# A change to a kernel

A Trainium2 kernel in Tile for eight cores. Each change is traced through the code before it is run; then its result is given, and at the end why.

## The inputs

From the reference program:

~~~python
D_MODEL = 1024
BATCH = 1
SEQ = 1024
DEPTH = 1
N_MIXERS = 2
N_LAYERS_A = (DEPTH + N_MIXERS - 1) // N_MIXERS
N_LAYERS_B = DEPTH // N_MIXERS
N_META = 16
D_RNN = D_MODEL
N_LRU_BLOCKS = 4
LRU_BLOCK = D_RNN // N_LRU_BLOCKS
CONV_WIDTH = 4
LRU_C = 8.0
HEAD_DIM = 64
N_Q_HEADS = D_MODEL // HEAD_DIM
N_KV_HEADS = 4
Q_PER_KV = N_Q_HEADS // N_KV_HEADS
WINDOW = 128
QKV_WIDTH = (N_Q_HEADS + 2 * N_KV_HEADS) * HEAD_DIM
N_BUCKETS = 32
MAX_EXACT = N_BUCKETS // 2
MAX_DISTANCE = WINDOW
N_EXPERTS = 64
TOP_K = 8
N_GROUPS = 8
TOPK_GROUPS = 4
D_EXPERT = 256
D_SHARED = 256
ROUTED_SCALE = 2.5
EXPERT_BLOCK = 256
ALPHA = (2 * DEPTH) ** 0.25
BETA = (8 * DEPTH) ** -0.25
LN_EPS = 1e-5
kernel_name = "hybrid_rglru_swa_sink_moe_deepnorm"
_drawn_inputs = setup_float32
def setup_float32(seed: int = 0) -> dict:
    key = jax.random.key(0)
    ks = jax.random.split(key, 24)
    f32 = jnp.float32
    nrm = lambda k, s, sc: jax.random.normal(k, s, f32) * sc
    u = jax.random.uniform(ks[8], (N_LAYERS_A, D_RNN), f32, minval=0.9, maxval=0.999)
    s8 = u ** (1.0 / LRU_C)
    a_param = jnp.log(s8) - jnp.log1p(-s8)
    return {
        "x": nrm(ks[0], (BATCH, SEQ, D_MODEL), 1.0),
        "meta_tokens": nrm(ks[1], (N_META, D_MODEL), 1.0),
        "rg_w_in": nrm(ks[2], (N_LAYERS_A, D_MODEL, 2 * D_RNN), D_MODEL ** -0.5),
        "rg_b_in": nrm(ks[3], (N_LAYERS_A, 2 * D_RNN), 0.01),
        "rg_conv_w": nrm(ks[4], (N_LAYERS_A, CONV_WIDTH, D_RNN), CONV_WIDTH ** -0.5),
        "rg_conv_b": nrm(ks[5], (N_LAYERS_A, D_RNN), 0.01),
        "rg_w_gates": nrm(ks[6], (N_LAYERS_A, N_LRU_BLOCKS, LRU_BLOCK, 2 * LRU_BLOCK), LRU_BLOCK ** -0.5),
        "rg_b_gates": nrm(ks[7], (N_LAYERS_A, N_LRU_BLOCKS, 2 * LRU_BLOCK), 0.01),
        "rg_a_param": a_param,
        "rg_w_out": nrm(ks[9], (N_LAYERS_A, D_RNN, D_MODEL), D_RNN ** -0.5 * BETA),
        "attn_w_qkv": nrm(ks[10], (N_LAYERS_B, D_MODEL, QKV_WIDTH), D_MODEL ** -0.5),
        "attn_sinks": nrm(ks[11], (N_LAYERS_B, N_Q_HEADS), 1.0),
        "attn_w_o": nrm(ks[12], (N_LAYERS_B, N_Q_HEADS * HEAD_DIM, D_MODEL), (N_Q_HEADS * HEAD_DIM) ** -0.5 * BETA),
        "rel_bias_table": nrm(ks[13], (N_BUCKETS, N_Q_HEADS), 0.5),
        "ln_gain": 1.0 + nrm(ks[14], (DEPTH, 2, D_MODEL), 0.02),
        "ln_bias": nrm(ks[15], (DEPTH, 2, D_MODEL), 0.02),
        "router_w": nrm(ks[16], (DEPTH, D_MODEL, N_EXPERTS), D_MODEL ** -0.5),
        "router_bias": nrm(ks[17], (DEPTH, N_EXPERTS), 0.01),
        "expert_w_gu": nrm(ks[18], (DEPTH, N_EXPERTS, D_MODEL, 2 * D_EXPERT), D_MODEL ** -0.5),
        "expert_w_down": nrm(ks[19], (DEPTH, N_EXPERTS, D_EXPERT, D_MODEL), D_EXPERT ** -0.5 * BETA),
        "shared_w_gu": nrm(ks[20], (DEPTH, D_MODEL, 2 * D_SHARED), D_MODEL ** -0.5),
        "shared_w_down": nrm(ks[21], (DEPTH, D_SHARED, D_MODEL), D_SHARED ** -0.5 * BETA),
    }
def setup_float32(seed=0):
    import zlib
    import numpy as np
    out = dict(_drawn_inputs(seed))
    spreads = {}
    factors = {'rg_b_gates': 16.76}
    for name, (base, spread) in spreads.items():
        noise = np.random.default_rng([zlib.crc32(name.encode()), seed]).standard_normal(out[name].shape)
        drawn = base * np.exp(spread * noise) if base else spread * noise
        out[name] = __import__('jax').numpy.asarray(drawn.astype(out[name].dtype))
    for name, factor in factors.items():
        out[name] = (out[name] * factor).astype(out[name].dtype)
    return out
def setup_inputs():
    return {k: jnp.asarray(v).astype(jnp.bfloat16) for k, v in setup_float32(0).items()}
~~~

## The kernel

This version passes the check below. Parts that the changes do not touch are left out, as marked.

~~~python
import concourse.bass as bass
from concourse.ap import dram_disjoint_views
from concourse import mybir
F16 = mybir.dt.float16
F32 = mybir.dt.float32
BF = mybir.dt.bfloat16
I32 = mybir.dt.int32
AF = mybir.ActivationFunctionType
OP = mybir.AluOpType
AX = mybir.AxisListType
P = 128
D = 1024
KD = 8
NC = 8
META = 16
PRE = 16
HALF = 512
L = PRE + HALF
NOIDX = 2000.0
EL = 8
FE = 256
ALPHA = 2.0 ** 0.25
EPS = 1e-5
CMAIN = 128
COV = 32
CAP = CMAIN + COV
CH = 400
# ... lines 28 to 42 left out
def kernel(tc, ins, outs):
# ... lines 44 to 46 left out
    bulk = []
    NOSYNC = mybir.DependencyInfo(mybir.DependencyClass.NoSync, mybir.DependencyReason.SCHED_ONLY)
    def after(b, a):
        tc.add_manual_dep(b.ins, a.ins.name, NOSYNC, reason="engine order")
    class Ordered:
# ... lines 52 to 61 stand in the diff
                return i_
            return call
    PE, DV, AC, GP = Ordered(nc.tensor), Ordered(nc.vector), Ordered(nc.scalar), Ordered(nc.gpsimd)
    def bulk_dma(o, i, window=4, gate=None):
        ins_ = nc.sync.dma_start(out=o, in_=i)
        if gate is not None:
            tc.add_manual_dep(ins_.ins, gate.ins.name, SYNC, reason="bulk gate")
        bulk.append(ins_)
        if len(bulk) > window:
            tc.add_manual_dep(ins_.ins, bulk[-1 - window].ins.name, SYNC, reason="bulk window")
        return ins_
    with (
        tc.tile_pool(name="const", bufs=1) as cp,
        tc.tile_pool(name="wts", bufs=1) as wp,
        tc.tile_pool(name="dram", bufs=1, space=bass.MemoryType.DRAM) as dr,
        tc.tile_pool(name="ps", bufs=1, space=bass.MemoryType.PSUM) as pp,
    ):
        def bank(shape, tag, dt=F32):
            return pp.tile(shape, dt, name="bank_" + tag, tag=tag, bufs=BANKS[tag])
        zero = cp.tile([P, D], BF, name="zero")
        nc.vector.memset(zero[:, 0:512], 0.0)
        nc.gpsimd.memset(zero[:, 512:], 0.0)
        iota_i = cp.tile([P, CAP], I32, name="iota_i")
# ... lines 85 to 87 left out
        iota1 = cp.tile([P, CAP], F16, name="iota1")
        nc.vector.tensor_scalar(out=iota1[:], in0=iota_i[:], scalar1=1.0, scalar2=None, op0=OP.add)
        iota = cp.tile([P, CAP], F16, name="iota")
        nc.vector.tensor_copy(iota[:], iota_i[:])
        pidx = cp.tile([P, 1], F32, name="pidx")
        nc.vector.tensor_copy(pidx[:], pidx_i[:])
        ident = cp.tile([P, P], BF, name="ident")
# ... lines 95 to 97 left out
        half1 = cp.tile([P, 2], F32, name="half1")
        h1all = dr.tile([1024, D], BF, name="h1all")
        acc = dr.tile([1024, D], BF, name="acc")
        hown = cp.tile([P, D], BF, name="hown")
        h1b = cp.tile([P, D], BF, name="h1b")
        lnp = cp.tile([P, 4, D], BF, name="lnp")
        rb = cp.tile([P, 64], BF, name="rb")
        rw = cp.tile([P, KD, 64], BF, name="rw")
        wout = wp.tile([P, KD, D], BF, name="wout", tag="wo")
        dn = [wp.tile([P, 2, D], BF, name=f"dn{e}") for e in range(EL)]
# ... lines 108 to 112 left out
        lrow = cp.tile([1, 2, D], BF, name="lrow")
        brow = cp.tile([1, 2, D], BF, name="brow")
# ... lines 115 to 120 left out
        rwf = cp.tile([P, KD, 64], F32, name="rwf")
        G = cp.tile([P, KD, 64], F32, name="G")
        SC = cp.tile([P, 2, 64], F32, name="SC")
        onesf = cp.tile([P, P], F32, name="onesf")
# ... lines 125 to 128 left out
        prm = cp.tile([P, 36], F32, name="prm")
        pa_pool = tc.tile_pool(name="pa", bufs=1)
        with pa_pool as pa:
# ... lines 132 to 151 left out
            wv = ins["rg_w_in"][0].rearrange("(k p) f -> p k f", p=P)
            for i in range(3):
                bulk_dma(xs[:, i, :], x[bass.ds(half * HALF + i * P, P), :], **big)
            for q in range(2):
                bulk_dma(win[:, 4 * q:4 * q + 4, 0:2 * P], wv[:, 4 * q:4 * q + 4, bass.ds(blk * 256 + 1024, 256)], **big)
            bulk_dma(xs[:, 3, :], x[bass.ds(half * HALF + 3 * P, P), :], **big)
            bulk_dma(wg[:], ins["rg_w_gates"][0, 0].rearrange("(k p) f -> p k f", p=P), **big)
            bulk_dma(win[:, :, 2 * P:], wv[:, :, bass.ds(blk * 256, 256)], **big)
            bin2 = ins["rg_b_in"][0].rearrange("(t f) -> t f", t=2)
            for t in range(2):
                nc.scalar.dma_start(out=prowb[2 * t:2 * t + 2, :], in_=rows2(bin2[1 - t, bass.ds(pida // 2 * 256, 256)]))
            nc.scalar.dma_start(out=prow2[0:8, :], in_=rows2(ins["ln_gain"][0, 0]))
            nc.scalar.dma_start(out=prow2[8:16, :], in_=rows2(ins["ln_bias"][0, 0]))
            pre = [AC.preload_act_table_set("natural_log_exp_and_others")]
            bulk_dma(rw[:], ins["router_w"][0].rearrange("(k p) e -> p k e", p=P), **big)
# ... lines 167 to 175 stand in the diff
                g_ = wp.tile([P, KD, 512], BF, name=f"gu{e}", tag=f"gu{e}")
                gu.append(g_)
                gv = ins["expert_w_gu"][0, e].rearrange("(k p) f -> p k f", p=P)
                for q in range(4):
                    bulk_dma(g_[:, 2 * q:2 * q + 2], gv[:, 2 * q:2 * q + 2], gate=gate)
                dv = ins["expert_w_down"][0, e].rearrange("(k p) f -> p k f", p=P)
# ... lines 182 to 187 stand in the diff
            xc = pa.tile([P, 2, L], BF, name="xc")
            sp = pa.tile([P, 24], F32, name="sp")
            e1 = pa.tile([P, CH], F32, name="e1")
            a = pa.tile([P, 2, L], F32, name="a")
# ... lines 192 to 194 left out
            ca = pa.tile([P, 2, L], BF, name="ca")
            y = pa.tile([P, 2, HALF], BF, name="y")
            pwm = bank([P, 512], "a")
            def warm(n):
                for _ in range(n):
                    PE.matmul(pwm[:], zero[:, 0:P], zero[:, 0:512], start=True, stop=True)
            GP.memset(xr[:, :, 0:3], 0.0)
            GP.memset(e1[:], 0.0)
            GP.memset(e1[:, PRE - 1:PRE], 1.0)
            DV.tensor_copy(half1[:, 0:1], flag[:, bass.ds(pidv % 2, 1)])
            DV.tensor_scalar(out=half1[:, 1:2], in0=half1[:, 0:1], scalar1=-1.0, scalar2=1.0, op0=OP.mult, op1=OP.add)
            GP.memset(zsa[:], 0.0)
            GP.memset(zsb[:], 0.0)
            warm(9)
            pt = bank([P, KD, 2, PRE], "t", BF)
# ... lines 210 to 220 left out
            def load_tile(i):
                pt = bank([P, KD, P], "t", BF)
# ... lines 223 to 231 left out
            for i in range(3):
                pt = load_tile(i)
# ... lines 234 to 248 left out
            def conv(c, j):
                c0, c1 = chunks[c]
                pu = bank([P, c1 - c0], "y")
                for k in range(4):
                    PE.matmul(pu[:], diag[:, j, k, :], xr[:, j, c0 + k:c1 + k], start=k == 0, stop=k == 3)
                if c == 0 and j == 0:
                    AC.activation(xc[:, j, c0:c1], pu[:], AF.Identity, bias=prm[:, CB + j:CB + 1 + j])
                else:
                    DV.tensor_scalar(out=xc[:, j, c0:c1], in0=pu[:], scalar1=prm[:, CB + j:CB + 1 + j], scalar2=None, op0=OP.add)
            def gate_mm(c, j, t):
                cs = slice(*chunks[c])
                pg = bank([P, cs.stop - cs.start], "t")
                for kk in range(2):
                    PE.matmul(pg[:], wg[:, kk, t * 256 + j * P:t * 256 + (j + 1) * P], xc[:, kk, cs], start=kk == 0, stop=kk == 1)
                dst = a if t == 1 else bx
                AC.activation(dst[:, j, cs], pg[:], AF.Tanh, scale=0.5, bias=sp[:, 12 + 2 * t + j:13 + 2 * t + j])
                if t == 1:
                    AC.activation(a[:, j, cs], a[:, j, cs], AF.Exp, scale=sp[:, 10 + j:11 + j], bias=sp[:, 10 + j:11 + j])
                    GP.tensor_tensor(out=a2[:, j, cs], in0=a[:, j, cs], in1=a[:, j, cs], op=OP.mult)
            def gate_fix(c):
                cs = slice(*chunks[c])
# ... lines 270 to 285 stand in the diff
                    i = len(ymm)
                    if i == 16:
                        return
                    j, k = i // 8, i % 8
                    if k == 0:
                        py_[j] = bank([P, HALF], "g")
                    ymm.append(PE.matmul(py_[j][:], win[:, k, (2 + j) * P:(3 + j) * P], hT[:, k, PRE:], start=k == 0, stop=k == KD - 1))
# ... lines 293 to 297 left out
            pt = load_tile(3)
            evac_tile(3, pt)
            gate_mm(0, 0, 1)
            gate_mm(0, 1, 1)
            xr_mm(1, 0)
# ... lines 303 to 310 stand in the diff
            gate_mm(1, 1, 1)
# ... lines 312 to 325 stand in the diff
            AC.copy(prm[:, 20:36], pst[:, 20:36])
            ccm = tc.collective(replica_groups=GROUPS, shared_outs=[zra[:], zrb[:]], sems=2)
            cc = ccm.__enter__()
            def payload(q0, q1, j, zt_, src):
                zq = zt_[:].rearrange("p (q h) f -> p q h f", h=2)
                return DV.tensor_tensor(out=zq[:, q0:q1, bass.ds(pidv % 2, 1), j * P:(j + 1) * P].rearrange("p q h t -> p q (h t)"), in0=y[:, j, q0 * P:q1 * P].rearrange("p (q t) -> p q t", t=P), in1=src[:, j, PRE + q0 * P:PRE + q1 * P].rearrange("p (q t) -> p q t", t=P), op=OP.mult)
            def mult(c, j, E):
                cs = slice(*chunks[c])
                E.tensor_tensor(out=bx[:, j, cs], in0=bx[:, j, cs], in1=a2[:, j, cs], op=OP.mult)
            def hscan(c, j):
                cs = slice(*chunks[c])
                DV.tensor_tensor_scan(out=hs[:, j, cs], data0=a[:, j, cs], data1=bx[:, j, cs], initial=0.0 if c == 0 else hs[:, j, CH - 1:CH], op0=OP.mult, op1=OP.add)
            mult(0, 1, GP)
# ... lines 339 to 346 left out
            for j in range(2):
                payload(0, 4, j, zsa, ca)
            na = cc.remote_dma_broadcast_einops(zra[:], zsa[:], remote_sem=cc.sems[0], rearrange="R p S t -> S p R t")
            DV.tensor_copy(zsf[:, :, P:], hs[:, :, L - 1].unsqueeze(1).to_broadcast([P, NC, 2]))
# ... lines 351 to 366 stand in the diff
                    PE.matmul(po[q][:], idm[:], hown[:, q * 512:(q + 1) * 512], start=i_ == 0, stop=False)
            def ln_bcast(w_):
                for i_ in range(2):
                    for q in range(2):
                        row = (lrow, brow)[i_]
                        pb_ = bank([P, 512], "t")
# ... lines 373 to 419 stand in the diff
                b_, j = k // 2, k % 2
# ... lines 421 to 427 stand in the diff
            lnw = wp.tile([P, D], F32, name="lnw", tag="wo")
            Wr = pm.tile([P, NC, EL], F32, name="Wr")
            h1views = dram_disjoint_views(h1all[:], 2)
# ... lines 431 to 441 stand in the diff
                for k in range(4):
                    PE.transpose(ptf[q][:, k, :], zt[:, (4 * q + k) * P:(4 * q + k + 1) * P], identf[:])
                AC.copy(zTf[:, 4 * q:4 * q + 4, :], ptf[q][:])
            for k in range(KD):
                PE.matmul(pl[:], zTf[:, k, :], G[:, k, :], start=k == 0, stop=k == KD - 1)
            mv = pm.tile([P, 6], F32, name="mv0")
            DV.bn_aggr(mv[:, 0:2], st[:].rearrange("p a b -> p (a b)"))
            DV.tensor_scalar(out=mv[:, 3:4], in0=mv[:, 1:2], scalar1=EPS, scalar2=None, op0=OP.add)
            GP.tensor_tensor(out=mv[:, 2:3], in0=mv[:, 3:4], in1=mhalf[:], op=OP.pow)
            DV.tensor_scalar(out=mv[:, 4:5], in0=mv[:, 0:1], scalar1=-1.0, scalar2=None, op0=OP.mult)
            ccm = tc.collective(replica_groups=GROUPS, shared_outs=[*h1views, Wr[:]], sems=3)
            cc = ccm.__enter__()
            nh = []
            sl = [slice(0, 512), slice(512, D)]
            def ln_a(q):
# ... lines 457 to 465 stand in the diff
            DV.scalar_tensor_tensor(out=lg[:, 1, :], in0=lg[:, 0, :], scalar=mv[:, 2:3], in1=SC[:, 1, :], op0=OP.mult, op1=OP.add)
            sc = pm.tile([P, 64], F32, name="sc")
            AC.activation(sc[:], lg[:, 1, :], AF.Tanh, scale=0.5)
            ln_b(1)
            DV.tensor_scalar(out=sc[:], in0=sc[:], scalar1=0.5, scalar2=0.5, op0=OP.mult, op1=OP.add)
            ch = pm.tile([P, 8, 8], F32, name="ch")
            chf = ch[:].rearrange("p g e -> p (g e)")
            DV.tensor_tensor(out=chf, in0=sc[:], in1=rb[:], op=OP.add)
# ... lines 474 to 477 left out
            DV.tensor_tensor(out=gs[:], in0=g8[:, :, 0], in1=g8[:, :, 1], op=OP.add)
# ... lines 479 to 481 left out
            DV.tensor_scalar(out=gm[:], in0=gs[:], scalar1=t8[:, 3:4], scalar2=-1e30, op0=OP.is_lt, op1=OP.mult)
            cm = pm.tile([P, 8, 8], F32, name="cm")
            DV.tensor_tensor(out=cm[:], in0=ch[:], in1=gm[:].unsqueeze(2).to_broadcast([P, 8, 8]), op=OP.add)
# ... lines 485 to 487 left out
            ws = pm.tile([P, 64], F32, name="ws")
            wsum = pm.tile([P, 2], F32, name="wsum")
            DV.scalar_tensor_tensor(out=ws[:], in0=cmf, scalar=e8[:, 7:8], in1=sc[:], op0=OP.is_ge, op1=OP.mult, accum_out=wsum[:, 0:1])
            DV.tensor_scalar(out=wsum[:, 1:2], in0=wsum[:, 0:1], scalar1=1e-20, scalar2=None, op0=OP.add)
# ... lines 492 to 503 stand in the diff
            ccm.__exit__(None, None, None)
# ... lines 505 to 524 stand in the diff
            mkf = mk[:].rearrange("p s e -> p (s e)")
# ... lines 526 to 536 stand in the diff
            rnd = pm.tile([P, 2], F32, name="rnd")
# ... lines 538 to 588 stand in the diff
                for j, e in enumerate(b["ex"]):
                    yield e, slice(j * P // n_, (j + 1) * P // n_), ({} if n_ == 1 else dict(tile_position=(0, j * P // n_)))
            def stage2(b):
# ... lines 592 to 645 stand in the diff
            blocks = []
# ... lines 647 to 669 stand in the diff
                    make(i + AHEAD)
                if i + 1 < len(order):
                    stage1(blocks[run[i + 1]])
                b = blocks[run[i]]
                stage2(b)
                if len(b["ex"]) > 1:
                    dedup(b)
# ... lines 677 to 682 stand in the diff
                    b = plan(e, posr, False)
                    stage1(b)
                    stage2(b)
                    stage3(b)
                nc.vector.tensor_scalar(out=posrf, in0=posrf, scalar1=-float(P), scalar2=None, op0=OP.add)
            rc = [wp.tile([P, NC, 512], BF, name=f"rc{q}", tag=f"gu{q}") for q in range(2)]
            accs = acc[:].rearrange("(s p) d -> p s d", p=P)
            shared_expert()
            z2 = pm.tile([P, D], F32, name="z2", tag="zt")
            st2 = pm.tile([P, 2, 6], F32, name="st2")
            pf = [bank([P, 512], "g") for _ in range(2)]
            for q in range(2):
                sl = slice(q * 512, (q + 1) * 512)
                for i_, idm in enumerate((identA, identB)):
                    nc.tensor.matmul(pf[q][:], idm[:], h1b[:, sl], start=i_ == 0, stop=False)
                for f in range(2):
                    nc.tensor.matmul(pf[q][:], sactT[:, f, :], sdn[:, f, sl], start=False, stop=False)
            pwm2 = bank([P, 512], "a")
            for _ in range(8):
                nc.tensor.matmul(pwm2[:], zero[:, 0:P], zero[:, 0:512], start=True, stop=True)
# ... lines 703 to 706 left out
            for q in range(2):
                sl = slice(q * 512, (q + 1) * 512)
# ... lines 709 to 717 left out
            for q in range(2):
                sl = slice(q * 512, (q + 1) * 512)
# ... lines 720 to 728 left out
~~~

## The check

Each version is built for the chip and then run in the instruction-level simulator with its race detector on. The run must end, and the outputs must be finite and agree with the reference within bounds. A version can fail by a data race, a semaphore race, a deadlock, NaN or inf, wrong values, a read of memory that it has not written, or a refusal by the build. The simulator fills memory that was never written with NaN and refuses most reads of bytes that still belong to an earlier tile. Tile gives a tile its slot at its first write; tiles of one tag take their slots in the order in which the code first writes them, while other ready work may be reordered; a deadlock over slots is found when the kernel is built. The race detector takes semaphore waits and drains, with what follows from them, as order. Queue order serves between TensorE's matmuls and transposes, except in the row-tile case below; on another engine it does not order a compute instruction's write after an earlier compute instruction's read, whatever the distance. It also counts as data races, when nothing orders them, two engines on one PSUM bank and 32-partition quadrant, reads included; two matmuls from different row tiles of one tiling mode into one bank and quadrant; and two Pool instructions in which different Q7 cores both read or both write the same 16 partitions, the cores being counted from each operand's start partition. A wait on an engine's compute instruction covers its earlier compute instructions. Most reads of SBUF or PSUM bytes last written under another tensor's name are refused, padding included.

## Change 1, to the kernel above

~~~diff
--- before.py
+++ after.py
@@ -52,10 +52,13 @@
         def __init__(self, eng):
             self.eng = eng
             self.prev = None
+            self.on = True
         def __getattr__(self, op):
             f = getattr(self.eng, op)
             def call(*a_, **k_):
                 i_ = f(*a_, **k_)
+                if not self.on:
+                    return i_
                 if self.prev is not None:
                     after(i_, self.prev)
                 self.prev = i_
@@ -167,9 +170,9 @@
             wov = ins["rg_w_out"][0].rearrange("(k p) f -> p k f", p=P)
             for q in range(8):
                 bulk_dma(wout[:, q, :], wov[:, q, :])
-            bulk_dma(rb[:], ins["router_bias"][0:1, :].to_broadcast([P, 64]))
-            bulk_dma(lrow[:], ins["ln_gain"][0].rearrange("(o a) d -> o a d", o=1))
-            bulk_dma(brow[:], ins["ln_bias"][0].rearrange("(o a) d -> o a d", o=1))
+            nc.scalar.dma_start(out=rb[:], in_=ins["router_bias"][0:1, :].to_broadcast([P, 64]))
+            nc.scalar.dma_start(out=lrow[:], in_=ins["ln_gain"][0].rearrange("(o a) d -> o a d", o=1))
+            nc.scalar.dma_start(out=brow[:], in_=ins["ln_bias"][0].rearrange("(o a) d -> o a d", o=1))
             accv = acc[:].rearrange("(n p) d -> p n d", p=P)
             gu = []
             def load_expert(e, gate=None):
@@ -182,6 +185,7 @@
                 for q in range(2):
                     bulk_dma(dn[e][:, q], dv[:, q], gate=gate)
             load_expert(0)
+            load_expert(1)
             hT = pa.tile([P, KD, L], BF, name="hT")
             diag = pa.tile([P, 2, 4, P], BF, name="diag")
             xr = pa.tile([P, 2, L + 3], BF, name="xr")
@@ -270,16 +274,14 @@
                 for j in range(2):
                     DV.scalar_tensor_tensor(out=bx[:, j, cs], in0=bx[:, j, cs], scalar=1.0, in1=xc[:, j, cs], op0=OP.add, op1=OP.mult)
                 if c == 0:
-                    DV.tensor_scalar(out=a[:, :, 0:PRE], in0=a[:, :, 0:PRE], scalar1=half1[:, 1:2], scalar2=None, op0=OP.mult)
                     DV.tensor_scalar(out=bx[:, :, 0:PRE], in0=bx[:, :, 0:PRE], scalar1=half1[:, 1:2], scalar2=None, op0=OP.mult)
                 DV.tensor_scalar(out=a2[:, :, cs], in0=a2[:, :, cs], scalar1=1.0, scalar2=None, op0=OP.min)
-            def cum(c):
+            def cum(c, j):
                 cs = slice(*chunks[c])
-                for j in range(2):
-                    if c == 0:
-                        DV.tensor_tensor_scan(out=ca[:, j, cs], data0=a[:, j, cs], data1=e1[:], initial=0.0, op0=OP.mult, op1=OP.add)
-                    else:
-                        DV.tensor_tensor_scan(out=ca[:, j, cs], data0=a[:, j, cs], data1=a[:, j, cs], initial=ca[:, j, CH - 1:CH], op0=OP.mult, op1=OP.bypass)
+                if c == 0:
+                    DV.tensor_tensor_scan(out=ca[:, j, cs], data0=a[:, j, cs], data1=e1[:], initial=0.0, op0=OP.mult, op1=OP.add)
+                else:
+                    DV.tensor_tensor_scan(out=ca[:, j, cs], data0=a[:, j, cs], data1=a[:, j, cs], initial=ca[:, j, CH - 1:CH], op0=OP.mult, op1=OP.bypass)
             ymm = []
             def y_mm(n):
                 for _ in range(n):
@@ -303,8 +305,11 @@
             xr_mm(1, 1)
             gate_mm(0, 0, 0)
             gate_mm(0, 1, 0)
+            DV.tensor_scalar(out=a[:, :, 0:PRE], in0=a[:, :, 0:PRE], scalar1=half1[:, 1:2], scalar2=None, op0=OP.mult)
             conv(1, 0)
             conv(1, 1)
+            cum(0, 0)
+            cum(0, 1)
             gate_fix(0)
             y_mm(2)
             gate_mm(1, 0, 1)
@@ -312,14 +317,14 @@
             y_mm(1)
             gate_mm(1, 0, 0)
             gate_mm(1, 1, 0)
-            cum(0)
             y_mm(16)
             gate_fix(1)
             for c, j in ((0, 0), (0, 1), (1, None)):
                 cs = slice(*chunks[c])
                 js = slice(j, j + 1) if j is not None else slice(0, 2)
                 AC.activation(a2[:, js, cs], a2[:, js, cs], AF.Sqrt, scale=-0.25, bias=sp[:, 16:17])
-            cum(1)
+            cum(1, 0)
+            cum(1, 1)
             for j in range(2):
                 AC.activation(y[:, j, :], py_[j][:], AF.Gelu_apprx_tanh, bias=prm[:, BI + 2 + j:BI + 3 + j])
             PE.transpose(pst[:, 20:36], prow2[:], ident[0:16, 0:16])
@@ -351,16 +356,13 @@
             for j in range(2):
                 plast = payload(0, 4, j, zsb, hs)
             nb = cc.remote_dma_broadcast_einops(zrb[:].bitcast(F32), zsf, remote_sem=cc.sems[1], rearrange="R p S t -> S p R t")
-            load_expert(1, plast)
             DV.tensor_copy(hown[:].unsqueeze(1), xs[:, bass.ds(pidv // 2, 1), :])
-            DV.tensor_copy(rwf[:], rw[:])
-            for k in range(KD):
-                DV.tensor_scalar(out=G[:, k, :], in0=rwf[:, k, :], scalar1=prm[:, 20 + k:21 + k], scalar2=None, op0=OP.mult)
             GS = pa.tile([P, 2, 64], F32, name="GS")
             Wb = pa.tile([P, KD, 64], F32, name="Wb")
-            DV.reduce_sum(GS[:, 0, :], G[:].rearrange("p k e -> p e k"), axis=AX.X)
-            DV.tensor_tensor(out=Wb[:], in0=rwf[:], in1=prm[:, 28:36].unsqueeze(2).to_broadcast([P, KD, 64]), op=OP.mult)
-            DV.reduce_sum(GS[:, 1, :], Wb[:].rearrange("p k e -> p e k"), axis=AX.X)
+            GP.tensor_copy(rwf[:], rw[:])
+            for k in range(KD):
+                GP.tensor_scalar(out=G[:, k, :], in0=rwf[:, k, :], scalar1=prm[:, 20 + k:21 + k], scalar2=None, op0=OP.mult)
+            GP.tensor_tensor(out=Wb[:], in0=rwf[:], in1=prm[:, 28:36].unsqueeze(2).to_broadcast([P, KD, 64]), op=OP.mult)
             po = [bank([P, 512], "g") for _ in range(2)]
             def resid(q):
                 for i_, idm in enumerate((identA, identB)):
@@ -373,47 +375,16 @@
                         PE.matmul(pb_[:], onesb[0:1, :], row[0:1, w_, q * 512:(q + 1) * 512], start=True, stop=True)
                         AC.copy(lnp[:, 2 * w_ + i_, q * 512:(q + 1) * 512], pb_[:])
             ln_bcast(0)
+            warm(5)
             resid(0)
             resid(1)
-            pS = bank([P, 2, 64], "m")
-            PE.matmul(pS[:].rearrange("p a e -> p (a e)"), onesf[:], GS[:].rearrange("p a e -> p (a e)"), start=True, stop=True)
-            AC.copy(SC[:], pS[:])
-            warm(8)
+            warm(2)
             cc.wait_inc(cc.sems[0], na, acquire=[zra[:]])
             cc.wait_inc(cc.sems[1], nb, acquire=[zrb[:]])
             ccm.__exit__(None, None, None)
-        with tc.tile_pool(name="pm", bufs=1) as pm, tc.tile_pool(name="pw", bufs=2) as pw:
-            identf = pm.tile([P, P], F32, name="identf")
-            nc.gpsimd.tensor_copy(identf[:], ident[:])
-            tri = pm.tile([P, P], F16, name="tri")
-            nc.vector.tensor_scalar(out=tri[:], in0=iota[:, 0:P], scalar1=pidx[:, 0:1], scalar2=None, op0=OP.is_gt)
-            tril = pm.tile([P, P], BF, name="tril")
-            nc.vector.tensor_scalar(out=tril[:], in0=iota[:, 0:P], scalar1=pidx[:, 0:1], scalar2=None, op0=OP.is_lt)
-            ones = pm.tile([P, P], F16, name="ones")
-            nc.gpsimd.memset(ones[:], 1.0)
-            mhalf = pm.tile([P, 1], F32, name="mhalf")
-            nc.gpsimd.memset(mhalf[:], -0.5)
-            thr = pm.tile([P, 8], F32, name="thr")
-            nc.vector.tensor_scalar(out=thr[:], in0=iota_i[:, 0:8], scalar1=float(P), scalar2=float(CAP), op0=OP.mult, op1=OP.add)
-            B = pm.tile([P, NC, EL, 2], F16, name="B")
-            tid = pm.tile([P, NC], F32, name="tid")
-            nc.vector.tensor_scalar(out=tid[:], in0=iota_i[:, 0:NC], scalar1=128.0, scalar2=-NOIDX, op0=OP.mult, op1=OP.add)
-            nc.vector.tensor_scalar(out=tid[:], in0=tid[:], scalar1=pidx[:, 0:1], scalar2=None, op0=OP.add)
-            nc.vector.tensor_copy(B[:, :, :, 0], tid[:].unsqueeze(2).to_broadcast([P, NC, EL]))
-            def finish_stats(st, gi):
-                mv = pm.tile([P, 6], F32, name=f"mv{gi}")
-                nc.vector.bn_aggr(mv[:, 0:2], st[:].rearrange("p a b -> p (a b)"))
-                nc.vector.tensor_scalar(out=mv[:, 3:4], in0=mv[:, 1:2], scalar1=EPS, scalar2=None, op0=OP.add)
-                nc.gpsimd.tensor_tensor(out=mv[:, 2:3], in0=mv[:, 3:4], in1=mhalf[:], op=OP.pow)
-                nc.vector.tensor_scalar(out=mv[:, 4:5], in0=mv[:, 0:1], scalar1=-1.0, scalar2=None, op0=OP.mult)
-                return mv
-            def apply_ln(zt, mv, gi, dst, q):
-                sl = slice(q * 512, (q + 1) * 512)
-                nc.vector.scalar_tensor_tensor(out=zt[:, sl], in0=zt[:, sl], scalar=mv[:, 0:1], in1=lnp[:, gi, sl], op0=OP.subtract, op1=OP.mult)
-                nc.vector.scalar_tensor_tensor(out=dst[:, sl], in0=zt[:, sl], scalar=mv[:, 2:3], in1=lnp[:, gi + 1, sl], op0=OP.mult, op1=OP.add)
-            hin = pm.tile([P, 4, 2], F32, name="hin")
+            hin = cp.tile([P, 4, 2], F32, name="hin")
             hini = DV.tensor_scalar(out=hin[:], in0=zrb[:].bitcast(F32).rearrange("p (b h) f -> p b h f", h=2)[:, :, 0, P:], scalar1=half1[:, 0:1], scalar2=None, op0=OP.mult)
-            zT = pm.tile([P, KD, P], BF, name="zT", tag="zT")
+            zT = cp.tile([P, KD, P], BF, name="zT")
             za4 = zra[:].rearrange("p (b h) f -> p b h f", h=2)
             zb4 = zrb[:].rearrange("p (b h) f -> p b h f", h=2)
             for k in range(KD):
@@ -421,7 +392,45 @@
                 yca = za4[:, b_, bass.ds(pidv % 2, 1), j * P:(j + 1) * P].rearrange("p h f -> p (h f)")
                 yhl = zb4[:, b_, bass.ds(pidv % 2, 1), j * P:(j + 1) * P].rearrange("p h f -> p (h f)")
                 DV.scalar_tensor_tensor(out=zT[:, k, :], in0=yca, scalar=hin[:, b_, j:j + 1], in1=yhl, op0=OP.mult, op1=OP.add)
+            DV.reduce_sum(GS[:, 0, :], G[:].rearrange("p k e -> p e k"), axis=AX.X)
+            DV.reduce_sum(GS[:, 1, :], Wb[:].rearrange("p k e -> p e k"), axis=AX.X)
+            for q in range(2):
+                for k in range(KD):
+                    PE.matmul(po[q][:], zT[:, k, :], wout[:, k, q * 512:(q + 1) * 512], start=False, stop=k == KD - 1)
+            pS = bank([P, 2, 64], "m")
+            PE.matmul(pS[:].rearrange("p a e -> p (a e)"), onesf[:], GS[:].rearrange("p a e -> p (a e)"), start=True, stop=True)
             load_expert(2, hini)
+            for n in range(8):
+                bulk_dma(accv[:, n, :], zero[:], gate=hini)
+        with tc.tile_pool(name="pm", bufs=1) as pm, tc.tile_pool(name="pw", bufs=2) as pw:
+            identf = pm.tile([P, P], F32, name="identf")
+            GP.tensor_copy(identf[:], ident[:])
+            tri = pm.tile([P, P], F16, name="tri")
+            DV.tensor_scalar(out=tri[:], in0=iota[:, 0:P], scalar1=pidx[:, 0:1], scalar2=None, op0=OP.is_gt)
+            tril = pm.tile([P, P], BF, name="tril")
+            DV.tensor_scalar(out=tril[:], in0=iota[:, 0:P], scalar1=pidx[:, 0:1], scalar2=None, op0=OP.is_lt)
+            ones = pm.tile([P, P], F16, name="ones")
+            GP.memset(ones[:], 1.0)
+            mhalf = pm.tile([P, 1], F32, name="mhalf")
+            GP.memset(mhalf[:], -0.5)
+            thr = pm.tile([P, 8], F32, name="thr")
+            DV.tensor_scalar(out=thr[:], in0=iota_i[:, 0:8], scalar1=float(P), scalar2=float(CAP), op0=OP.mult, op1=OP.add)
+            B = pm.tile([P, NC, EL, 2], F16, name="B")
+            tid = pm.tile([P, NC], F32, name="tid")
+            DV.tensor_scalar(out=tid[:], in0=iota_i[:, 0:NC], scalar1=128.0, scalar2=-NOIDX, op0=OP.mult, op1=OP.add)
+            DV.tensor_scalar(out=tid[:], in0=tid[:], scalar1=pidx[:, 0:1], scalar2=None, op0=OP.add)
+            DV.tensor_copy(B[:, :, :, 0], tid[:].unsqueeze(2).to_broadcast([P, NC, EL]))
+            def finish_stats(st, gi):
+                mv = pm.tile([P, 6], F32, name=f"mv{gi}")
+                DV.bn_aggr(mv[:, 0:2], st[:].rearrange("p a b -> p (a b)"))
+                DV.tensor_scalar(out=mv[:, 3:4], in0=mv[:, 1:2], scalar1=EPS, scalar2=None, op0=OP.add)
+                GP.tensor_tensor(out=mv[:, 2:3], in0=mv[:, 3:4], in1=mhalf[:], op=OP.pow)
+                DV.tensor_scalar(out=mv[:, 4:5], in0=mv[:, 0:1], scalar1=-1.0, scalar2=None, op0=OP.mult)
+                return mv
+            def apply_ln(zt, mv, gi, dst, q):
+                sl = slice(q * 512, (q + 1) * 512)
+                DV.scalar_tensor_tensor(out=zt[:, sl], in0=zt[:, sl], scalar=mv[:, 0:1], in1=lnp[:, gi, sl], op0=OP.subtract, op1=OP.mult)
+                DV.scalar_tensor_tensor(out=dst[:, sl], in0=zt[:, sl], scalar=mv[:, 2:3], in1=lnp[:, gi + 1, sl], op0=OP.mult, op1=OP.add)
             zt = pm.tile([P, D], F32, name="zt", tag="zt")
             zTf = pm.tile([P, KD, P], F32, name="zTf", tag="zTf")
             st = pm.tile([P, 2, 6], F32, name="st0")
@@ -431,11 +440,10 @@
             h1v = [v.rearrange("(r p) d -> p r d", p=P) for v in h1views]
             ptf = [None, None]
             for q in range(2):
-                for k in range(KD):
-                    PE.matmul(po[q][:], zT[:, k, :], wout[:, k, q * 512:(q + 1) * 512], start=False, stop=k == KD - 1)
                 sl = slice(q * 512, (q + 1) * 512)
                 AC.copy(zt[:, sl], po[q][:])
                 DV.bn_stats(st[:, q, :], po[q][:])
+            AC.copy(SC[:], pS[:])
             pl = bank([P, 64], "a")
             for q in range(2):
                 ptf[q] = bank([P, 4, P], "t")
@@ -457,9 +465,11 @@
                 DV.scalar_tensor_tensor(out=lnw[:, sl[q]], in0=zt[:, sl[q]], scalar=mv[:, 0:1], in1=lnp[:, 0, sl[q]], op0=OP.subtract, op1=OP.mult)
             def ln_b(q):
                 DV.scalar_tensor_tensor(out=h1b[:, sl[q]], in0=lnw[:, sl[q]], scalar=mv[:, 2:3], in1=lnp[:, 1, sl[q]], op0=OP.mult, op1=OP.add)
+            def send_h1(q):
                 nh.append(cc.remote_dma_broadcast_einops(h1v[q][:, :, sl[q]], h1b[:, sl[q]], remote_sem=cc.sems[q], repeat="R p d -> S p R d"))
             ln_a(0)
             ln_b(0)
+            send_h1(0)
             ln_a(1)
             lg = pm.tile([P, 2, 64], F32, name="lg")
             DV.scalar_tensor_tensor(out=lg[:, 0, :], in0=SC[:, 0, :], scalar=mv[:, 4:5], in1=pl[:], op0=OP.mult, op1=OP.add)
@@ -492,12 +502,11 @@
             DV.reciprocal(wsum[:, 1:2], wsum[:, 1:2])
             W = pm.tile([P, 64], F32, name="W")
             wlast = DV.tensor_scalar(out=W[:], in0=ws[:], scalar1=wsum[:, 1:2], scalar2=2.5, op0=OP.mult, op1=OP.mult)
-            for n in range(4):
-                bulk_dma(accv[:, n, :], zero[:], gate=wlast)
             ln_bcast(1)
-            pwm = bank([P, 512], "y")
-            warm(10)
+            pwm = bank([P, 512], "a")
+            warm(8)
             nw = cc.remote_dma_broadcast_einops(Wr[:], W[:].rearrange("p (s e) -> p s e", s=NC), remote_sem=cc.sems[2], rearrange="R p S e -> S p R e")
+            send_h1(1)
             cc.wait_inc(cc.sems[0], nh[0], acquire=[h1views[0]])
             cc.wait_inc(cc.sems[1], nh[1], acquire=[h1views[1]])
             cc.wait_inc(cc.sems[2], nw, acquire=[Wr[:]])
@@ -505,20 +514,20 @@
             def shared_expert():
                 pth = bank([P, KD, P], "t", BF)
                 for k in range(KD):
-                    nc.tensor.transpose(pth[:, k, :], h1b[:, k * P:(k + 1) * P], ident[:])
-                h1T = pm.tile([P, KD, P], BF, name="h1T", tag="zT")
-                nc.scalar.copy(h1T[:], pth[:])
+                    PE.transpose(pth[:, k, :], h1b[:, k * P:(k + 1) * P], ident[:])
+                h1T = pm.tile([P, KD, P], BF, name="h1T")
+                AC.copy(h1T[:], pth[:])
                 psg = bank([P, 512], "g")
                 for k in range(KD):
-                    nc.tensor.matmul(psg[:], h1T[:, k, :], sgu[:, k, :], start=k == 0, stop=k == KD - 1)
+                    PE.matmul(psg[:], h1T[:, k, :], sgu[:, k, :], start=k == 0, stop=k == KD - 1)
                 ssl = pm.tile([P, FE], F32, name="ssl")
-                nc.scalar.activation(ssl[:], psg[:, 0:FE], AF.Silu)
+                AC.activation(ssl[:], psg[:, 0:FE], AF.Silu)
                 sact = pm.tile([P, FE], BF, name="sact")
-                nc.vector.tensor_tensor(out=sact[:], in0=psg[:, FE:], in1=ssl[:], op=OP.mult)
+                DV.tensor_tensor(out=sact[:], in0=psg[:, FE:], in1=ssl[:], op=OP.mult)
                 psT = bank([P, 2, P], "a", BF)
                 for f in range(2):
-                    nc.tensor.transpose(psT[:, f, :], sact[:, f * P:(f + 1) * P], ident[:])
-                nc.scalar.copy(sactT[:], psT[:])
+                    PE.transpose(psT[:, f, :], sact[:, f * P:(f + 1) * P], ident[:])
+                AC.copy(sactT[:], psT[:])
             sactT = pm.tile([P, 2, P], BF, name="sactT")
             Wrf = Wr[:].rearrange("p s e -> p (s e)")
             mk = pm.tile([P, NC, EL], F16, name="mk")
@@ -526,11 +535,11 @@
             mki = DV.tensor_scalar(out=mkf, in0=Wrf, scalar1=0.0, scalar2=None, op0=OP.is_gt)
             DV.tensor_copy(B[:, :, :, 1], Wr[:])
             ppos = bank([P, 2, 64], "m")
-            nc.tensor.matmul(ppos[:, 0, :], tri[:], mkf, start=True, stop=False)
+            PE.matmul(ppos[:, 0, :], tri[:], mkf, start=True, stop=False)
             for j in range(1, NC):
-                nc.tensor.matmul(ppos[:, 0, j * EL:], ones[:], mkf[:, 0:(NC - j) * EL], start=False, stop=j == NC - 1)
+                PE.matmul(ppos[:, 0, j * EL:], ones[:], mkf[:, 0:(NC - j) * EL], start=False, stop=j == NC - 1)
             for s in range(NC):
-                nc.tensor.matmul(ppos[:, 1, 0:EL], ones[:], mk[:, s, :], start=s == 0, stop=s == NC - 1)
+                PE.matmul(ppos[:, 1, 0:EL], ones[:], mk[:, s, :], start=s == 0, stop=s == NC - 1)
             pos = pm.tile([P, NC, EL], F16, name="pos")
             posf = pos[:].rearrange("p s e -> p (s e)")
             DV.scalar_tensor_tensor(out=posf, in0=ppos[:, 0, :], scalar=1.0, in1=mkf, op0=OP.add, op1=OP.mult)
@@ -538,51 +547,51 @@
             rndi = pm.tile([P, 1], I32, name="rndi")
             posr = pm.tile([P, NC, EL], F16, name="posr")
             posrf = posr[:].rearrange("p s e -> p (s e)")
+            DV.reduce_max(rnd[:, 0:1], ppos[:, 1, 0:EL], axis=AX.X)
             rcmp = pm.tile([P, 8], F32, name="rcmp")
             def rounds():
-                DV.reduce_max(rnd[:, 0:1], ppos[:, 1, 0:EL], axis=AX.X)
                 DV.tensor_scalar(out=rcmp[:], in0=thr[:], scalar1=rnd[:, 0:1], scalar2=None, op0=OP.is_lt)
                 DV.reduce_sum(rnd[:, 1:2], rcmp[:], axis=AX.X)
                 DV.tensor_copy(rndi[:], rnd[:, 1:2])
                 DV.tensor_scalar(out=posrf, in0=posf, scalar1=-float(CAP), scalar2=None, op0=OP.add)
             def indices(mt):
                 idx = pw.tile([P, 2], I32, name="idx", tag="idx", bufs=12)
-                nc.vector.tensor_scalar(out=idx[:, 0:1], in0=mt[:, 0:1], scalar1=NOIDX, scalar2=1023.0, op0=OP.add, op1=OP.min)
-                nc.vector.tensor_scalar(out=idx[:, 1:2], in0=mt[:, 0:1], scalar1=NOIDX, scalar2=None, op0=OP.add)
+                DV.tensor_scalar(out=idx[:, 0:1], in0=mt[:, 0:1], scalar1=NOIDX, scalar2=1023.0, op0=OP.add, op1=OP.min)
+                DV.tensor_scalar(out=idx[:, 1:2], in0=mt[:, 0:1], scalar1=NOIDX, scalar2=None, op0=OP.add)
                 return idx
             def gather(idx):
                 xg = pw.tile([P, D], BF, name="xg", tag="xg", bufs=4)
-                nc.gpsimd.indirect_dma_start(out=xg[:], out_offset=None, in_=h1all[:], in_offset=bass.IndirectOffsetOnAxis(ap=idx[:, 0:1], axis=0))
-                return xg
+                gi = GP.indirect_dma_start(out=xg[:], out_offset=None, in_=h1all[:], in_offset=bass.IndirectOffsetOnAxis(ap=idx[:, 0:1], axis=0))
+                return xg, gi
             mo = [pm.tile([P, 2], F32, name=f"mo{q}") for q in range(2)]
             def plan(e, pos_, ov):
                 A = pw.tile([P, NC, CAP], F16, name="A", tag="A", bufs=2)
                 w_ = CAP if ov else CMAIN
-                nc.vector.tensor_tensor(out=A[:, :, 0:w_], in0=iota1[:, 0:w_].unsqueeze(1).to_broadcast([P, NC, w_]), in1=pos_[:, :, e:e + 1].to_broadcast([P, NC, w_]), op=OP.is_equal)
+                DV.tensor_tensor(out=A[:, :, 0:w_], in0=iota1[:, 0:w_].unsqueeze(1).to_broadcast([P, NC, w_]), in1=pos_[:, :, e:e + 1].to_broadcast([P, NC, w_]), op=OP.is_equal)
                 pmt = bank([P, 2, 2], "m")
                 for s in range(NC):
-                    nc.tensor.matmul(pmt[:, 0, :], A[:, s, 0:CMAIN], B[:, s, e, :], start=s == 0, stop=s == NC - 1)
+                    PE.matmul(pmt[:, 0, :], A[:, s, 0:CMAIN], B[:, s, e, :], start=s == 0, stop=s == NC - 1)
                 mt = pw.tile([P, 2], F32, name="mt", tag="mt", bufs=12)
-                nc.vector.tensor_copy(mt[:], pmt[:, 0, :])
+                DV.tensor_copy(mt[:], pmt[:, 0, :])
                 idx = indices(mt)
-                xg = gather(idx)
+                xg, gi = gather(idx)
                 if ov:
                     j = e % 4
                     r = slice(32 * j, 32 * j + 32)
                     for s in range(NC):
-                        nc.tensor.matmul(pmt[r, 1, :], A[:, s, CMAIN:CAP], B[:, s, e, :], start=s == 0, stop=s == NC - 1, tile_position=(0, 32 * j))
-                    nc.vector.tensor_copy(mo[e // 4][r, :], pmt[r, 1, :])
-                return dict(ex=[e], mt=mt, idx=idx, xg=xg)
+                        PE.matmul(pmt[r, 1, :], A[:, s, CMAIN:CAP], B[:, s, e, :], start=s == 0, stop=s == NC - 1, tile_position=(0, 32 * j))
+                    DV.tensor_copy(mo[e // 4][r, :], pmt[r, 1, :])
+                return dict(ex=[e], mt=mt, idx=idx, xg=xg, gi=gi)
             def plan_ov(q):
                 idx = indices(mo[q])
-                return dict(ex=[4 * q + j for j in range(4)], mt=mo[q], idx=idx, xg=gather(idx))
+                return dict(ex=[4 * q + j for j in range(4)], mt=mo[q], idx=idx, xg=gather(idx)[0])
             def stage1(b):
                 pt = bank([P, KD, P], "t", BF)
                 for k in range(KD):
-                    nc.tensor.transpose(pt[:, k, :], b["xg"][:, k * P:(k + 1) * P], ident[:])
+                    PE.transpose(pt[:, k, :], b["xg"][:, k * P:(k + 1) * P], ident[:])
                 xgT = pw.tile([P, KD, P], BF, name="xgT", tag="xgT", bufs=2)
-                nc.vector.tensor_copy(xgT[:, 0:4], pt[:, 0:4])
-                nc.scalar.copy(xgT[:, 4:8], pt[:, 4:8])
+                DV.tensor_copy(xgT[:, 0:4], pt[:, 0:4])
+                AC.copy(xgT[:, 4:8], pt[:, 4:8])
                 b["xgT"] = xgT
             def parts(b):
                 n_ = len(b["ex"])
@@ -592,54 +601,54 @@
                 pg = bank([P, 512], "g")
                 for k in range(KD):
                     for e, r, kw in parts(b):
-                        nc.tensor.matmul(pg[r, :], b["xgT"][:, k, r], gu[e][:, k, :], start=k == 0, stop=k == KD - 1, **kw)
+                        PE.matmul(pg[r, :], b["xgT"][:, k, r], gu[e][:, k, :], start=k == 0, stop=k == KD - 1, **kw)
                 sl_ = pw.tile([P, FE], F32, name="sl_", tag="sl", bufs=2)
                 act = pw.tile([P, FE], BF, name="act", tag="act", bufs=2)
-                nc.scalar.activation(sl_[:], pg[:, 0:FE], AF.Silu)
-                nc.vector.scalar_tensor_tensor(out=act[:], in0=pg[:, FE:], scalar=b["mt"][:, 1:2], in1=sl_[:], op0=OP.mult, op1=OP.mult)
+                AC.activation(sl_[:], pg[:, 0:FE], AF.Silu)
+                DV.scalar_tensor_tensor(out=act[:], in0=pg[:, FE:], scalar=b["mt"][:, 1:2], in1=sl_[:], op0=OP.mult, op1=OP.mult)
                 b["act"] = act
             def dedup(b):
                 idx = b["idx"]
                 tk = pw.tile([P, 4], F32, name="tk", tag="tk", bufs=2)
-                nc.vector.tensor_scalar(out=tk[:, 0:1], in0=b["mt"][:, 0:1], scalar1=NOIDX, scalar2=None, op0=OP.add)
+                DV.tensor_scalar(out=tk[:, 0:1], in0=b["mt"][:, 0:1], scalar1=NOIDX, scalar2=None, op0=OP.add)
                 ptk = bank([P, P], "m")
-                nc.tensor.matmul(ptk[:], tk[:, 0:1].to_broadcast([P, P]), identf[:], start=True, stop=True)
+                PE.matmul(ptk[:], tk[:, 0:1].to_broadcast([P, P]), identf[:], start=True, stop=True)
                 same = pw.tile([P, P], BF, name="same", tag="same", bufs=2)
-                nc.vector.tensor_scalar(out=same[:], in0=ptk[:], scalar1=tk[:, 0:1], scalar2=None, op0=OP.is_equal)
+                DV.tensor_scalar(out=same[:], in0=ptk[:], scalar1=tk[:, 0:1], scalar2=None, op0=OP.is_equal)
                 junk = pw.tile([P, P], BF, name="junk", tag="junk", bufs=1)
-                nc.vector.scalar_tensor_tensor(out=junk[:], in0=ptk[:], scalar=tk[:, 0:1], in1=tril[:], op0=OP.is_equal, op1=OP.mult, accum_out=tk[:, 1:2])
-                nc.vector.tensor_scalar(out=tk[:, 2:3], in0=tk[:, 1:2], scalar1=0.0, scalar2=4096.0, op0=OP.is_gt, op1=OP.mult)
-                nc.vector.tensor_tensor(out=tk[:, 3:4], in0=tk[:, 2:3], in1=tk[:, 0:1], op=OP.add)
-                nc.vector.tensor_copy(idx[:, 1:2], tk[:, 3:4])
+                DV.scalar_tensor_tensor(out=junk[:], in0=ptk[:], scalar=tk[:, 0:1], in1=tril[:], op0=OP.is_equal, op1=OP.mult, accum_out=tk[:, 1:2])
+                DV.tensor_scalar(out=tk[:, 2:3], in0=tk[:, 1:2], scalar1=0.0, scalar2=4096.0, op0=OP.is_gt, op1=OP.mult)
+                DV.tensor_tensor(out=tk[:, 3:4], in0=tk[:, 2:3], in1=tk[:, 0:1], op=OP.add)
+                DV.tensor_copy(idx[:, 1:2], tk[:, 3:4])
                 b["same"] = same
             def stage3(b):
                 act = b["act"]
                 pa_ = bank([P, 2, P], "a", BF)
                 for f in range(2):
-                    nc.tensor.transpose(pa_[:, f, :], act[:, f * P:(f + 1) * P], ident[:])
+                    PE.transpose(pa_[:, f, :], act[:, f * P:(f + 1) * P], ident[:])
                 actT = pw.tile([P, 2, P], BF, name="actT", tag="actT", bufs=2)
-                nc.vector.tensor_copy(actT[:], pa_[:])
+                DV.tensor_copy(actT[:], pa_[:])
                 yt = pw.tile([P, D], BF, name="yt", tag="yt", bufs=3)
                 for q in range(2):
                     py = bank([P, 512], "y")
                     for f in range(2):
                         for e, r, kw in parts(b):
-                            nc.tensor.matmul(py[r, :], actT[:, f, r], dn[e][:, f, q * 512:(q + 1) * 512], start=f == 0, stop=f == 1, **kw)
+                            PE.matmul(py[r, :], actT[:, f, r], dn[e][:, f, q * 512:(q + 1) * 512], start=f == 0, stop=f == 1, **kw)
                     if q == 0:
-                        nc.vector.tensor_copy(yt[:, 0:512], py[:])
+                        DV.tensor_copy(yt[:, 0:512], py[:])
                     else:
-                        nc.scalar.copy(yt[:, 512:], py[:])
+                        AC.copy(yt[:, 512:], py[:])
                 if "same" in b:
                     yd = pw.tile([P, D], BF, name="yd", tag="yt", bufs=3)
                     for q in range(2):
                         pd = bank([P, 512], "y")
-                        nc.tensor.matmul(pd[:], b["same"][:], yt[:, q * 512:(q + 1) * 512], start=True, stop=True)
+                        PE.matmul(pd[:], b["same"][:], yt[:, q * 512:(q + 1) * 512], start=True, stop=True)
                         if q == 0:
-                            nc.vector.tensor_copy(yd[:, 0:512], pd[:])
+                            DV.tensor_copy(yd[:, 0:512], pd[:])
                         else:
-                            nc.scalar.copy(yd[:, 512:], pd[:])
+                            AC.copy(yd[:, 512:], pd[:])
                     yt = yd
-                nc.gpsimd.indirect_dma_start(out=acc[:], out_offset=bass.IndirectOffsetOnAxis(ap=b["idx"][:, 1:2], axis=0), in_=yt[:], in_offset=None, compute_op=OP.add, bounds_check=1023, oob_is_err=False)
+                GP.indirect_dma_start(out=acc[:], out_offset=bass.IndirectOffsetOnAxis(ap=b["idx"][:, 1:2], axis=0), in_=yt[:], in_offset=None, compute_op=OP.add, bounds_check=1023, oob_is_err=False)
             order = [0, 1, 2, 3, "o0", 4, 5, 6, 7, "o1"]
             run = [0, 1, 2, 3, 4, 5, 6, 7, 9, 8]
             AHEAD = 3
@@ -647,23 +656,24 @@
             def make(i):
                 o = order[i]
                 blocks.append(plan(o, pos, True) if isinstance(o, int) else plan_ov(int(o[1])))
-            for n in range(4, 8):
-                bulk_dma(accv[:, n, :], zero[:], gate=mki)
             sgu = wp.tile([P, KD, 512], BF, name="sgu", tag="sgu")
             sdn = wp.tile([P, 2, D], BF, name="sdn", tag="sdn")
-            for e in range(3, EL):
-                load_expert(e, mki)
+            load_expert(3, wlast)
+            for i in range(AHEAD):
+                make(i)
+                if i == 0:
+                    g0 = blocks[0]["gi"]
+                    for e in range(4, EL):
+                        load_expert(e, g0)
             sgv = ins["shared_w_gu"][0].rearrange("(k p) f -> p k f", p=P)
             for q in range(4):
-                bulk_dma(sgu[:, 2 * q:2 * q + 2], sgv[:, 2 * q:2 * q + 2], gate=mki)
+                bulk_dma(sgu[:, 2 * q:2 * q + 2], sgv[:, 2 * q:2 * q + 2], gate=g0)
             sdv = ins["shared_w_down"][0].rearrange("(k p) f -> p k f", p=P)
             for q in range(2):
-                bulk_dma(sdn[:, q], sdv[:, q], gate=mki)
-            for i in range(AHEAD):
-                make(i)
+                bulk_dma(sdn[:, q], sdv[:, q], gate=g0)
             rounds()
             pwm = bank([P, 512], "y")
-            warm(10)
+            warm(8)
             stage1(blocks[0])
             for i in range(len(order)):
                 if i + AHEAD < len(order):
@@ -677,6 +687,8 @@
                 if i > 0:
                     stage3(blocks[run[i - 1]])
             stage3(blocks[run[-1]])
+            for o in (PE, DV, AC, GP):
+                o.on = False
             nr = nc.values_load(rndi[0:1, 0:1], min_val=0, max_val=8)
             with tc.For_i(0, nr, 1):
                 for e in range(EL):
~~~

### Trace

1. Hunks in order.
 - `Ordered` gains an `on` flag.
 - `rb`, `lrow` and `brow` load from the scalar queue instead of through `bulk_dma`.
 - `load_expert(1)` becomes early and ungated.
 - The `a[:, :, 0:PRE]` mask leaves `gate_fix`, and `cum` takes `j` and runs earlier.
 - `rwf`, `G` and `Wb` move to `GP`; the `GS` sums and `pS` (bank "m") go after `zT`.
 - `hin` and `zT` move to `cp`; the `po` matmuls, `load_expert(2)` and all eight `acc` zeroings move inside the `pa` block.
 - The setup in `pm` uses the ordered wrappers; `SC` is copied after `po`.
 - `send_h1(1)` goes after the `W` broadcast; `pwm` changes from "y" to "a".
 - The expert phase uses wrappers; `h1T` loses tag "zT"; `reduce_max` leaves `rounds`.
 - Loads 4 to 7 are gated on the first gather, and `o.on = False` precedes `For_i`.

2. Does the `on` flag break `__getattr__`? `self.on = True` is an instance attribute, so lookup never reaches `__getattr__`. With `on` false the call returns before `after(i_, self.prev)`, so no edge leads from an instruction in `For_i` to one outside it.

3. Scalar-queue loads: plain copies with the same operands. `rb` is first read at `chf`, and `lrow`/`brow` in `ln_bcast`. Each is a tracked read after a DMA write, so Tile puts the waits there.

4. Mask move. Could `a2` see a masked `a`, or `ca` an unmasked one? `gate_mm(0, j, 1)` writes `a` by Tanh and Exp, then `GP.tensor_tensor(out=a2...)` reads it; both trips precede the new `DV.tensor_scalar(out=a[:, :, 0:PRE]...)`. In the old text the mask also came after `a2`. The Pool read before the Vector write is tracked. `cum(0,0)` and `cum(0,1)` come after the mask. `gate_fix` as printed never reads `a`. `cum(1, j)` starts from `ca[:, j, 399:400]`, written by `cum(0, j)`, and its `a` chunk came from `gate_mm(1, j, 1)`. The values are the same.

5. Pool operands: `rw`, `rwf`, `G`, `Wb` and `prm` are all SBUF, so the Trainium skill's ban on GPSIMD touching PSUM is not met. All start at partition 0 over 128 rows, so each Q7 core stays on its own sixteen partitions in all of these instructions. `prm[:, 20:36]` is written by `AC.copy` before; that is a tracked cross-engine read.

6. `po` accumulation. `resid(q)` opens each bank with `start=i_ == 0`, then identB with `start=False`. Eight k trips per q follow with `start=False`, the last with `stop` at k=7. Between them come `warm(2)` into "a" only. Does a matmul with start clear `po`'s bits? `pS` is in "m", a different bank, and `ln_bcast` uses "t" before `resid`. The Trainium skill's PSUM page says the clear covers one 2 KiB bank, so `po` keeps its sums. `zT` is written at all k=0..7 before the first matmul.

7. Lifetimes over the `pa` exit. `pS` and `po` live in `pp`; `GS` and `Wb` are last read inside `pa`. `hin` and `zT` in `cp` are written under these names before being read. `lnw` takes tag "wo" after `wout`'s last read, the `po` matmuls, which stand earlier in `PE` order.

8. Bank "a": `pl` is read by `DV.scalar_tensor_tensor(out=lg[:, 0, :]...)` before the new `pwm` is first written by `warm(8)`. Even with one buffer, the release precedes in each engine's order. `BANKS` is left out.

9. Does the imposed order close a slot cycle in the expert loop? Bank "m": `ppos` is last read by `reduce_max`, now ahead of `make(0)`; `pmt` is read inside `plan` by `mt` and, for ov, by `mo`. `xg` has 4 buffers: at i=0 `make(3)` takes the fourth. At i=1 `make(4)` needs block 0's slot, transposed by `stage1(blocks[0])` before the loop. At i=6 `make(9)` needs block 5's, transposed at i=4. At i=7 `stage1(blocks[9])`, at i=8 `stage1(blocks[8])`: both exist. `xgT` holds blocks i and i+1: two buffers. `act` holds i and i-1: two. `yt` and `yd` finish in `stage3`, three buffers. Every wait points backwards.

10. Bulk gates: `g0` is the first gather's instruction, since `gather` returns a pair and `plan` stores `gi`; `plan_ov` takes `[0]`. The gather needs `h1all` and `idx`, not experts 4 to 7, so `load_expert(e, g0)` waits on nothing behind it. Each load waits on the fourth before it in `bulk`; `load_expert(3, wlast)` precedes. Scatters into `acc` follow all eight zero writes as tracked writes to one DRAM tile.

11. Semaphores: `nh[0]` on `sems[0]`, `nw` on `sems[2]`, `nh[1]` on `sems[1]`; one sender kind each, so changing the issue order lets no wait be met by another increment. `h1b`'s second half is written by `ln_b(1)` before. `sl` is still the two-slice list when `send_h1(1)` runs; `ln_bcast` does not rebind it, and the loop that does comes later.

12. Space. `cp` grows by `zT` 8·128·2 = 2048 bytes plus 32 for `hin`; `pm` loses `hin`, while `h1T` keeps the 2048 that the "zT" tag had. The net growth is 2048 bytes a partition. Tiles in left-out lines prevent an exact total. A rough sum of visible tiles: the experts' 8·12288 bytes, `wout` 16384, shared weights 12288, `pw` about 29 KB, `pm` about 17 KB, `cp` about 33 KB. That is about 201 KiB, near 208 KiB, so a refusal cannot be excluded; some placements are assumed and the true margin is not shown.

13. `rounds`: `rnd[:, 0:1]` is written by `reduce_max` before `rcmp` reads it; `rndi` follows before `values_load`. In `For_i`, the calls to `plan`, `stage1`, `stage2` and `stage3` return unchained.

14. Weighing: no race, wrong value or cycle appears on the printed lines. The riskiest new access is `po` across the `pa` boundary, closed by the `pp` placement and the single `start` in `resid`. The remaining doubt is the 2 KB growth in a nearly full SBUF, and bank counts that are left out. The forecast is a pass.

Verdict before the run: it passes the check (chance of passing: 70 in 100).

### Result

The version passed the check.

## Why change 1 passed

A near version deadlocked:

~~~text
concourse.bass_interp.DeadlockException: Deadlock detected!
Tile rc0_2077 (needed by I-2128, InstRemoteDMABroadcastHostgenTriggerAnt from kernel.py::715) is waiting for a slot of tag 'gu0' of pool 'wts' (bufs=1); all of that tag's slots are held by gu0_207.
Tile rc1_2078 (needed by I-2128, InstRemoteDMABroadcastHostgenTriggerAnt from kernel.py::715) is waiting for a slot of tag 'gu1' of pool 'wts' (bufs=1); all of that tag's slots are held by gu1_214.
Tile bank_m_734 (needed by I-735, InstMatmult from kernel.py::59) is waiting for a slot of tag 'm' of pool 'ps' (bufs=1); all of that tag's slots are held by bank_m_698.
[cut]
~~~

From that version to this one:

~~~diff
--- before.py
+++ after.py
@@ -548,7 +548,7 @@
             posr = pm.tile([P, NC, EL], F16, name="posr")
             posrf = posr[:].rearrange("p s e -> p (s e)")
+            DV.reduce_max(rnd[:, 0:1], ppos[:, 1, 0:EL], axis=AX.X)
             rcmp = pm.tile([P, 8], F32, name="rcmp")
             def rounds():
-                DV.reduce_max(rnd[:, 0:1], ppos[:, 1, 0:EL], axis=AX.X)
                 DV.tensor_scalar(out=rcmp[:], in0=thr[:], scalar1=rnd[:, 0:1], scalar2=None, op0=OP.is_lt)
                 DV.reduce_sum(rnd[:, 1:2], rcmp[:], axis=AX.X)
~~~

The risky place is PSUM tag "m", which the message shows with `bufs=1`. `ppos` and then `pmt` in `plan` take that slot. `make(0)` runs before `rounds()`, and `plan` now uses the wrappers, so each `DV` instruction gets an edge from the one before by `after(i_, self.prev)`.

In the near version the last reader of `ppos`, `DV.reduce_max(rnd[:, 0:1], ppos[:, 1, 0:EL], axis=AX.X)`, sat in `rounds()`. It was therefore chained behind `DV.tensor_copy(mt[:], pmt[:, 0, :])`, which needs the `pmt` matmuls, which need the slot that only `reduce_max` frees. The message shows `bank_m_734`, needed by I-735, a matmul, waiting while `bank_m_698` holds the only slot. These are `pmt` and `ppos`, since moving the one `reduce_max` line, which reads `ppos`, removes the deadlock. The `rc0` and `rc1` entries are likely downstream, since the experts' last reads never come.

In this version `reduce_max` is written before `rcmp` and hence before `make(0)`; the edge points the other way and the slot is freed first. The kernel before the change also had `reduce_max` in `rounds()`, but its `plan` used `nc.vector`, outside the chain, so nothing held `reduce_max` behind `pmt`.

The rule comes from the message and the code: a slot is freed by its holder's last use, here a read, and no ordering edge may put that use behind the next holder.

On a chip. No chip run of this version is shown, and a pass in the simulator leaves that open.

The trace in hindsight. Step 9 decided it: "`ppos` is last read by `reduce_max`, now ahead of `make(0)`", which puts the release of bank "m" before `pmt`. It did not follow what happens with `reduce_max` left in `rounds()`.

Step 14 ranked `po` as riskiest, while the near version failed at `ppos` and `pmt`.

Step 12 rested on assumed sizes, and step 14 left the bank counts open; step 8 held even with one buffer, so it did not need the left-out `BANKS`. The result settles that everything fits and builds. The message confirms one buffer for "m". Step 9's "Every wait points backwards" covered only some tags; `ptk`, also in "m", was not walked.

To carry over. When a change chains instructions that were free to be reordered, check each single-buffer PSUM tag: where the last reader of the old tile and the first reader of the next tile of that tag stand in one chain, the last reader of the old tile must come before the first reader of the next.
